# A change to a kernel

A Trainium2 kernel in Tile. Each change is traced through the code before it is run; then its result is given, and at the end why.

## The inputs

From the reference program:

~~~python
D_MODEL = 1024
BATCH = 1
SEQ = 2048
DEPTH = 1
DEC_BATCH = 1
DEC_SEQ = 2048
PAST_LEN = 128
HEAD_DIM = 64
A_HEADS = 8
A_KV_HEADS = 2
A_GROUP = A_HEADS // A_KV_HEADS
B_HEADS = 8
A_WIDTH = A_HEADS * HEAD_DIM
A_KV_WIDTH = A_KV_HEADS * HEAD_DIM
B_WIDTH = B_HEADS * HEAD_DIM
MIX_WIDTH = A_WIDTH + B_WIDTH
WINDOW = 128
A_BLOCK = 128
ROT_DIM = HEAD_DIM // 4
ROPE_THETA = 500000.0
GRID_W = 64
NA_ROWS_MAX = 8
NA_COLS = 16
NA_COL_BLOCK = 16
NA_KEY_COLS = 32
NA_N_COL_BLOCKS = GRID_W // NA_COL_BLOCK
PLE_DIM = 256
EPS = 1e-6
IN_WIDTHS = (A_WIDTH, A_KV_WIDTH, A_KV_WIDTH, A_WIDTH, B_WIDTH, B_WIDTH, B_WIDTH, B_WIDTH)
IN_WIDTH = sum(IN_WIDTHS)
IN_SPLITS = [int(v) for v in np.cumsum(IN_WIDTHS)[:-1]]
kernel_name = 'hymba_style_window_gqa_neighbourhood_encoder'
_drawn_inputs = setup_inputs
def setup_inputs(seed: int = 0) -> dict:
    key = jax.random.key(seed)
    ks = jax.random.split(key, 16)
    f32 = jnp.float32
    nrm = jax.random.normal
    return {
        'x_prompt': nrm(ks[0], (BATCH, SEQ, D_MODEL), f32),
        'x_sample': nrm(ks[1], (DEC_BATCH, DEC_SEQ, D_MODEL), f32),
        'p_prompt': nrm(ks[2], (DEPTH, BATCH, SEQ, PLE_DIM), f32),
        'p_sample': nrm(ks[3], (DEPTH, DEC_BATCH, DEC_SEQ, PLE_DIM), f32),
        'norm_w': 1.0 + 0.02 * nrm(ks[4], (DEPTH, D_MODEL), f32),
        'w_in': nrm(ks[5], (DEPTH, D_MODEL, IN_WIDTH), f32) * D_MODEL ** -0.5,
        'q_norm_a': 1.0 + 0.02 * nrm(ks[6], (DEPTH, HEAD_DIM), f32),
        'k_norm_a': 1.0 + 0.02 * nrm(ks[7], (DEPTH, HEAD_DIM), f32),
        'sink_a': 0.5 * nrm(ks[8], (DEPTH, A_HEADS), f32),
        'q_norm_b': 1.0 + 0.02 * nrm(ks[9], (DEPTH, HEAD_DIM), f32),
        'k_norm_b': 1.0 + 0.02 * nrm(ks[10], (DEPTH, HEAD_DIM), f32),
        'rpb_b': 0.1 * nrm(ks[11], (DEPTH, B_HEADS, 2 * NA_ROWS_MAX - 1, 2 * NA_COLS - 1), f32),
        'w_out': nrm(ks[12], (DEPTH, MIX_WIDTH, D_MODEL), f32) * MIX_WIDTH ** -0.5,
        'w_ple': nrm(ks[13], (DEPTH, PLE_DIM, D_MODEL), f32) * PLE_DIM ** -0.5,
        'w_ple_gate': nrm(ks[14], (DEPTH, D_MODEL, D_MODEL), f32) * D_MODEL ** -0.5,
    }
def setup_inputs(seed=0):
    import zlib
    import numpy as np
    out = dict(_drawn_inputs(seed))
    spreads = {}
    factors = {'norm_w': 8.0,
     'q_norm_a': 8.0,
     'k_norm_a': 8.0,
     'sink_a': 8.0,
     'q_norm_b': 8.0,
     'k_norm_b': 8.0,
     'rpb_b': 8.0,
     'p_prompt': 3.543,
     'p_sample': 3.551,
     'w_ple': 3.537,
     'w_ple_gate': 5.069}
    for name, (base, spread) in spreads.items():
        noise = np.random.default_rng([zlib.crc32(name.encode()), seed]).standard_normal(out[name].shape)
        drawn = base * np.exp(spread * noise) if base else spread * noise
        out[name] = jnp.asarray(drawn.astype(out[name].dtype))
    for name, factor in factors.items():
        out[name] = (out[name] * factor).astype(out[name].dtype)
    return out
~~~

## The kernel

This version passes the check below. Parts that the changes do not touch are left out, as marked.

~~~python
from contextlib import ExitStack
from functools import partial
from itertools import chain, islice
import numpy as np
import concourse.bass as bass
import concourse.tile as tile
from concourse import mybir
from concourse.masks import make_identity
F32 = mybir.dt.float32
F32R = mybir.dt.float32r
AF = mybir.ActivationFunctionType
ALU = mybir.AluOpType
AX = mybir.AxisListType
SEQ = 2048
DM = 1024
NT = SEQ // 128
KT = DM // 128
HD = 64
# ... lines 19 to 21 left out
COL_WIN = {0: (0, 24), 1: (8, 32), 2: (24, 32), 3: (40, 24)}
def window(b, cb):
    c0, nc_ = COL_WIN[cb]
    r0, wide, narrow = ROW_WIN[b]
    nr = wide if nc_ == 32 else narrow
    rows = 5 if nr == 15 else 4
# ... lines 28 to 32 left out
def query_rows(b, cb, j):
    r0, _, _, _, rows = window(b, cb)
    k0 = r0 + rows * j
    see = [r for r in range(8) if k0 - 7 <= min(max(8 * b + r - 4, 0), 24) <= k0 + rows - 1]
    return (see[0], max(see[-1] + 1, 4)) if see[0] == 0 else (min(see[0], 4), see[-1] + 1)
def bias_offsets():
    off, pos = {}, 0
    for b in (0, 1, 3):
        for cb in (0, 1, 3):
            _, nr, _, nc_, _ = window(b, cb)
# ... lines 43 to 45 left out
BIAS_OFF, BIAS_COLS = bias_offsets()
PSB = {"pj": 3, "sc": 3, "ms": 2}
PSM = {"pt": "sc"}
SB = 5
# ... lines 50 to 62 left out
TW = 512
# ... lines 64 to 78 left out
def emit(ctx, tc, io):
    nc = tc.nc
    dram = ctx.enter_context(tc.tile_pool(name="dram", bufs=1, space=bass.MemoryType.DRAM))
    cp = ctx.enter_context(tc.tile_pool(name="const", bufs=1))
    pp = ctx.enter_context(tc.tile_pool(name="psum", bufs=2, space=bass.MemoryType.PSUM))
    def ptile(shape, tag, name):
        tag = PSM.get(tag, tag)
        return pp.tile(shape, F32, tag=tag, name=name, bufs=PSB[tag])
    ident = cp.tile([128, 128], F32, tag="ident", name="ident")
# ... lines 88 to 94 left out
    hr_b = cp.tile([128, 2 * NT], F32, tag="hr_b", name="hr_b")
# ... lines 96 to 105 left out
    main = ctx.enter_context(tc.tile_pool(name="main", bufs=1))
# ... lines 107 to 128 left out
    jobs, hold, step = [], [0], [2]
    P = tc.keep_in_program_order
    def pump(n=1):
        for _, job in jobs[:n]:
# ... lines 133 to 140 left out
    def w_block(half, tag, j):
# ... lines 142 to 146 left out
        c0 = 1280 + 1024 * half + (512 if tag == "wb" else 0)
        return io["w_in"][128 * j:128 * j + 128, c0:c0 + 512]
    def load_w(half, tag):
        ws = []
        hold[0], step[0] = HOLD[tag], 4
        for j in range(KT):
            w = main.tile([128, 2, 512], F32R, tag=f"{tag}{j}", name=f"{tag}{j}", bufs=1)
            if (half, tag, j) in parts_d:
                nc.sync.dma_start(w.bitcast(F32), parts_d[half, tag, j])
            else:
                raw = w[:, 1].bitcast(F32)
                nc.sync.dma_start(raw, plain_d[half, tag, j])
                jobs.append((f"{tag}{j}", partial(split_w, w, raw, nw[:, j:j + 1], P)))
            ws.append(w)
        return ws
    pre, due = [], []
    def presplit(load):
        if load:
            if due:
                key, t, slot = due.pop()
                nc.sync.dma_start(parts_d[key], t[:, 0:2].bitcast(F32))
            if to_split:
                if not pre:
                    pre.extend([ap.tile([128, 4, 512], F32R, tag="raw", name="pre", bufs=1), 0])
                pre[1] += 1
                due.append((to_split.pop(0), pre[0], 2 + pre[1] % 2))
                key, t, slot = due[0]
                nc.sync.dma_start(t[:, slot].bitcast(F32), w_block(*key))
        elif due:
            key, t, slot = due[0]
            raw, sc = t[:, slot].bitcast(F32), nw[:, key[2]:key[2] + 1]
            if key[0] in ("p", "o"):
                behind(nc.scalar.copy(t[:, 0], raw))
                behind(nc.vector.tensor_tensor(out=t[:, 1], in0=raw, in1=t[:, 0].bitcast(F32), op=ALU.subtract))
            else:
                behind(nc.scalar.activation(t[:, 0], raw, AF.Copy, scale=sc))
                behind(nc.vector.scalar_tensor_tensor(out=t[:, 1], in0=raw, scalar=sc, in1=t[:, 0].bitcast(F32),
                                                      op0=ALU.mult, op1=ALU.subtract))
    def store_last():
        key, t, slot = due.pop()
        nc.sync.dma_start(parts_d[key], t[:, 0:2].bitcast(F32))
        pre.clear()
    def load_first(st, j, c, n):
        k = st.shape[1]
        nc.sync.dma_start(st[:, :, :n], io["w_in"][128 * j:128 * (j + k), c:c + n].rearrange("(j p) c -> p j c", p=128))
        return [st[:, i, :n] for i in range(k)]
    last_pe = []
    def pinned(ins):
        if last_pe:
            tc.add_manual_dep(ins.ins, last_pe.pop().name,
                              mybir.DependencyInfo(mybir.DependencyClass.NoSync, mybir.DependencyReason.DATA),
                              reason="tensor engine order")
        last_pe.append(ins.ins)
    def behind(ins):
        tc.add_manual_dep(ins.ins, last_pe[-1].name,
                          mybir.DependencyInfo(mybir.DependencyClass.NoSync, mybir.DependencyReason.DATA),
                          reason="behind the product")
    def mm(out, lhsT, rhs, start, stop):
        pinned(nc.tensor.matmul(out, lhsT, rhs, start=start, stop=stop))
    def tr(out, in_, eye=ident):
        pinned(nc.tensor.transpose(out, in_, eye))
    def project(ps, xr, w, cost):
        for k in range(KT):
# ... lines 210 to 223 stand in the diff
            yield
# ... lines 225 to 232 stand in the diff
            es = ap.tile([128, 4], F32, tag="es", name="es", bufs=3)
# ... lines 234 to 240 stand in the diff
        nc.gpsimd.tensor_tensor(out=g2, in0=gs.rearrange("p (h d) -> p h d", h=4),
                                in1=rd.unsqueeze(2).broadcast_to([128, 4, HD]), op=ALU.mult)
        sm["g2"] = g2.rearrange("p h d -> p (h d)")
        yield
    def split_q(pqt, q1, q2, part):
        a, z = 64 * part, 64 - 64 * part
        pin = P if part else lambda ins: ins
        pin(nc.scalar.copy(q1[part][a:a + 64], pqt[a:a + 64]))
        yield True
        pin(nc.vector.tensor_tensor(out=q2[part][a:a + 64], in0=pqt[a:a + 64], in1=q1[part][a:a + 64].bitcast(F32),
                                    op=ALU.subtract))
        nc.gpsimd.tensor_copy(q1[part][z:z + 64], q1[part][a:a + 64])
        yield True
# ... lines 254 to 260 left out
    def load_block(key, tag, bufs):
        kind, f, i = key
        staged[key] = main.tile([128, 512], F32, tag=tag, name="st" + kind, bufs=bufs)
        if kind == "n":
            s, t = divmod(f, NT)
            src = io["x_n"][s][128 * t:128 * t + 128]
        else:
            src = io["x_a"][f] if f < 2 * NT else io["x_b"][f % (2 * NT)]
        nc.sync.dma_start(staged[key], src[:, 512 * i:512 * i + 512])
    def load_next():
        key = next(loads, None)
        if key is not None:
            load_block(key, "stage", 2)
    xt, stats = {}, {}
    def split(f, i, pin=lambda ins: ins, low=nc.gpsimd):
        if f >= 6 * NT:
            return
        if i == 0:
            xt[f] = main.tile([128, 2, KT, 128], F32R, tag="xr", name="xr", bufs=2)
        raw = staged.pop(("x", f, i)).rearrange("p (k t) -> p k t", k=4)
        hi, lo = (xt[f][:, a, 4 * i:4 * i + 4] for a in range(2))
        pin(nc.scalar.copy(hi, raw))
        low.tensor_tensor(out=lo, in0=raw, in1=hi.bitcast(F32), op=ALU.subtract)
        if f > 1:
            load_next()
    def square(f, i):
# ... lines 287 to 293 left out
        sqr = nc.scalar.activation(xn, xn, AF.Square, accum_out=ssq[:, 10 + i:11 + i])
# ... lines 295 to 303 left out
    warm = ap.tile([128, 512], F32R, tag="ot", name="warm", bufs=2)
    nc.vector.memset(warm.bitcast(F32), 0.0)
    ps = ptile([128, 512], "ms", "pwarm")
    for i in range(8):
        mm(ps, warm[:, :128], warm, True, True)
    wx = big([128, KT, 2, 256], F32R, "wx")
    w_q, w_g = ([main.tile([128, 2, 512], F32R, tag=f"{t}{j}", name=f"{t}{j}", bufs=1) for j in range(KT)]
                for t in ("wa", "wb"))
    st = [main.tile([128, 4, 256], F32, tag="p_t", name="ws", bufs=3) for _ in range(2)]
    raws_x, raws_q, raws_g = [], [], []
    for i in range(2):
        load_block(("x", 0, i), "stage", 2)
        raws_x += load_first(st[0][:, 2 * i:2 * i + 2], 2 * i, 0, 256)
    for i in range(2):
        raws_x += load_first(st[1][:, 2 * i:2 * i + 2], 4 + 2 * i, 0, 256)
    for i in range(2):
        load_block(("x", 1, i), "s", SB)
    raws_q += load_first(main.tile([128, 2, 512], F32, tag="p_t", name="ws", bufs=3), 0, 256, 512)
    raw = ap.tile([128, 4, 512], F32, tag="raw", name="ws", bufs=1)
    raws_q += load_first(raw[:, 0:2], 2, 256, 512)
    for i in range(2):
        load_block(("n", 0, i), "s", SB)
    raws_q += load_first(raw[:, 2:4], 4, 256, 512)
    cs = main.tile([128, 2, NT, 16], F32, tag="s", name="cs", bufs=SB)
    nc.sync.dma_start(cs, io["rope"])
    rw = ap.tile([128, 4, 16], F32, tag="rw", name="rw")
    nc.sync.dma_start(rw, io["rope_w"].partition_broadcast(128))
    for i in range(2):
        split(0, i, low=nc.vector)
# ... lines 333 to 340 left out
    raws_q += load_first(main.tile([128, 2, 512], F32, tag="p_t", name="ws", bufs=3), 6, 256, 512)
# ... lines 342 to 347 left out
    blocks = [(half, tag, j) for half in range(2) for tag in ("wa", "wb") for j in range(KT)]
    parts_d = {(half, tag, j): dram.tile([128, 2, 512], F32, tag=f"sp_{half}{tag}{j}", name=f"sp_{half}{tag}{j}")
               for half, tag, j in blocks if half == 0 or tag == "wa" or j % 2 == 0}
    for half, tag, j in [("p", m, j) for m in range(2) for j in range(2)] + \
            [("o", name, j) for name in ("a11", "a12", "a22") for j in range(4)]:
        parts_d[half, tag, j] = dram.tile([128, 2, 512], F32, tag=f"sp_{half}{tag}{j}", name=f"sp_{half}{tag}{j}")
    to_split = list(parts_d)
    plain_d = {}
    for key in blocks:
        if key not in parts_d:
            plain_d[key] = dram.tile([128, 512], F32, tag="pl_%d%s%d" % key, name="pl_%d%s%d" % key)
            copies.append((plain_d[key], w_block(*key)))
# ... lines 360 to 366 stand in the diff
        nc.vector.tensor_tensor(out=tab[i // 2][:, i % 2], in0=cs[:, i % 2],
                                in1=rw[:, i].unsqueeze(1).broadcast_to([128, NT, 16]), op=ALU.mult)
    for j in (0, 2):
# ... lines 370 to 376 stand in the diff
    ks_a = big([128, 2, SEQ], F32R, "ks_a")
    vv = big([128, NT, 2, 2, HD], F32R, "vv")
    q2s = []
    for i in range(2):
        t = ap.tile([128, 2, 512], F32R, tag=f"q2{i}", name=f"q2{i}")
        nc.gpsimd.memset(t[64:128, 0].bitcast(F32), 0.0)
        nc.gpsimd.memset(t[0:64, 1].bitcast(F32), 0.0)
        q2s.append(t)
    ks_b, w_b, held = [], {}, {}
    v_d = {(half, s, cb): dram.tile([32, COL_WIN[cb][1], 4, 2, HD], F32, tag=f"v_d{half}{s}{cb}", name=f"v_d{half}{s}{cb}")
           for half in range(2) for s in range(2) for cb in range(4)}
    HS, HG, HN = {PX[0]: 0, PX[1]: 1}, {PG[0]: 0, PG[1]: 1}, {PN[0]: 0, PN[1]: 1}
    late = []
    last = {2 * NT - 2: 48, 4 * NT - 2: 24, 6 * NT - 2: 24}
    HX = {PB[0]: 0, PB[1]: 1}
    def keys_a(kt, t):
        pkt = ptile([128, 128], "ms", "pkt")
        tr(pkt, kt[:, 0:2, :].rearrange("p h d -> p (h d)"))
        c = slice(128 * t, 128 * t + 128)
        for e in range(2):
            a = 64 * e
            nc.scalar.activation(ks_a[a:a + 64, e, c], pkt[a:a + 64], AF.Copy, scale=wk[a:a + 64, 0:1])
        for e in range(2):
            a, z = 64 * e, 64 - 64 * e
            nc.vector.scalar_tensor_tensor(out=ks_a[z:z + 64, e, c], in0=pkt[a:a + 64], scalar=wk[a:a + 64, 0:1],
                                           in1=ks_a[a:a + 64, e, c].bitcast(F32), op0=ALU.mult, op1=ALU.subtract)
    def proj_a(f):
        s, t = divmod(f, NT)
        xr, ms, (ssq, ee) = xt.pop(f), ms_a[:, f:f + 1], stats.pop(f)
        ka = 22 if f in last else KA
        early = 1 < f < 2 * NT - 1
        pk = ptile([128, 256], "pj" if f > 1 else "sc", "pk")
        for i, c in enumerate(project(pk, xr, lambda k, b: wx[:, k, b, :], 112)):
# ... lines 410 to 412 left out
        P(nc.vector.tensor_scalar(out=ms, in0=ssq[:, 10:11], scalar1=ssq[:, 11:12], scalar2=1.0 / DM,
                                  op0=ALU.add, op1=ALU.mult))
        P(nc.vector.tensor_scalar(out=ee, in0=ms, scalar1=EPS, scalar2=EPS * EPS, op0=ALU.mult, op1=ALU.add))
        sq2 = ap.tile([128, 512], F32, tag="sq", name="sq2", bufs=2)
        nc.scalar.activation(sq2[:, :128], pk[:, 0:128], AF.Square)
        nc.vector.tensor_reduce(out=ssq[:, 8:10], in_=sq2[:, :128].rearrange("p (h d) -> p h d", d=HD),
                                op=ALU.add, axis=AX.X)
# ... lines 420 to 422 left out
        def values():
            P(nc.scalar.activation(vv[:, t, :, 0, :], pv, AF.Copy, scale=y[:, 10:11]))
            P(nc.vector.scalar_tensor_tensor(out=vv[:, t, :, 1, :], in0=pv, scalar=y[:, 10:11],
                                             in1=vv[:, t, :, 0, :].bitcast(F32), op0=ALU.mult, op1=ALU.subtract))
        def rope(v, n, tb):
            r = ap.tile([128, 2, 8, 16], F32, tag="vr_", name="r", bufs=2)
            cb_ = tab[tb][:, 0, t, :].unsqueeze(1).broadcast_to([128, n, 16])
            sb_ = tab[tb][:, 1, t, :].unsqueeze(1).broadcast_to([128, n, 16])
# ... lines 431 to 440 left out
        def keys():
# ... lines 442 to 463 left out
        sq = ap.tile([128, 512], F32, tag="sq", name="sq", bufs=2)
# ... lines 465 to 490 left out
        gs = ap.tile([128, 512], F32, tag="qg", name="gs", bufs=6)
        nc.scalar.activation(gs, pg, AF.Tanh, scale=y[:, 11:12])
        def gate():
            P(nc.vector.scalar_tensor_tensor(out=gs, in0=gs, scalar=1.0, in1=pg, op0=ALU.add, op1=ALU.mult))
        if 1 < f < 2 * NT - 2:
            late.append(gate)
        else:
            gate()
        held[f] = q, gs, y
# ... lines 500 to 504 left out
    def combine():
        for i in range(2):
            for j in range(4):
                r = ap.tile([128, 2, 1024], F32, tag="raw", name="raw", bufs=1)
                w = io[("w_out", "w_gate")[i]]
# ... lines 510 to 513 left out
                for out, a, b, op in ((a22, a21, a22, ALU.add), (a21, a11, a21, ALU.subtract),
                                      (a11, a22, a11, ALU.subtract), (a12, a12, a11, ALU.subtract)):
# ... lines 516 to 521 left out
    def regroup(s):
        c = slice(NT * s, NT * s + NT)
        nc.sync.dma_start(ms_d[s * SEQ:(s + 1) * SEQ].rearrange("(t p) -> p t", p=128), ms_a[:, c])
        rows = ms_d.rearrange("(r k c) -> r k c", k=4, c=16)
        regroups.extend((ms_b[:, i:i + 1], rows[8 * (i // 4):8 * (i // 4) + 8, i % 4, :].rearrange("r c -> c r"))
                        for i in range(NT * s, NT * s + NT))
    regroups = []
    def regroup_next():
        for dst, src in regroups[:2]:
            P(nc.sync.dma_start(dst, src))
        del regroups[:2]
    def stats_b(s):
        c = slice(NT * s, NT * s + NT)
        tc.keep_in_program_order(nc.vector.tensor_scalar(out=ep_b[:, c], in0=ms_b[:, c], scalar1=EPS,
                                                         scalar2=EPS * EPS, op0=ALU.mult, op1=ALU.add))
        nc.vector.tensor_scalar(out=ms_b[:, c], in0=ms_b[:, c], scalar1=EPS, scalar2=None, op0=ALU.add)
        rsqrt(ms_b[:, c], rs_b[:, c], NT)
        nc.vector.tensor_scalar_mul(hr_b[:, c], rs_b[:, c], 0.5)
    qrest = {}
# ... lines 541 to 599 stand in the diff
        return {"sc": sc, "pt": pt, "po": po, "fin": fin, "prep": lambda _: nxt(f) if kv else None,
                "den": lambda _: next(got["ex"]), "rest": lambda _: None if kv else next(qrest[f])}
    pending = []
    def keys_b(kt, b, cb):
        pkt = ptile([128, 2, 16, 8], "ms", "pktb")
        for i in range(2):
            tr(pkt[:, i].rearrange("p c r -> p (c r)"), kt[:, 2 * i:2 * i + 2, :].rearrange("p h d -> p (h d)"))
        for e in range(2):
            a, z = 64 * e, 64 - 64 * e
            hi, lo = (ks_b[e][p:p + 64, 8 * b:8 * b + 8, :, 16 * cb:16 * cb + 16].rearrange("p r i c -> p i c r")
                      for p in (a, z))
            nc.scalar.copy(hi, pkt[a:a + 64])
            nc.vector.tensor_tensor(out=lo, in0=pkt[a:a + 64], in1=hi.bitcast(F32), op=ALU.subtract)
    def proj_b(f):
        half, st = divmod(f - 2 * NT, 2 * NT)
        s, j = divmod(st, NT)
        b, cb = divmod(j, 4)
        if f < 2 * NT + 8:
            regroup_next()
        if not ks_b:
            ks_b.extend(big([128, 32, 2, 64], F32R, f"ks_b{e}") for e in range(2))
        w_qk, w_vg = w_b[half]
        xr = xt.pop(f)
        pk = ptile([128, 512], "pj", "pqk")
        for i, c in enumerate(project(pk, xr, lambda k, b: ready("wa", k, w_qk)[:, b, :], 215)):
            at = i + 24 if f in last else i
            if i == PD and f == 2 * NT + 9:
                stats_b(1)
            if at in HX:
                split(f + 1, HX[at])
# ... lines 630 to 632 left out
        sq = ap.tile([128, 512], F32, tag="sq", name="sqb", bufs=2)
        nc.scalar.activation(sq, pk, AF.Square)
        ssq = ap.tile([128, 8], F32, tag="ssq", name="ssqb", bufs=3)
        nc.vector.tensor_reduce(out=ssq, in_=sq.rearrange("p (h d) -> p h d", d=HD), op=ALU.add, axis=AX.X)
        vr = ap.tile([128, 8], F32, tag="vr", name="vrb", bufs=2)
        y = ap.tile([128, 8], F32, tag="y", name="yb", bufs=4)
        nc.vector.tensor_scalar(out=vr, in0=ssq, scalar1=1.0 / HD, scalar2=ep_b[:, st:st + 1],
                                op0=ALU.mult, op1=ALU.add)
# ... lines 641 to 643 left out
        def normed():
            for dst, c in ((kt, 4), (qg[:, 0], 0)):
                behind(nc.vector.tensor_tensor(out=dst, in0=pk[:, 64 * c:64 * c + 256].rearrange("p (h d) -> p h d", d=HD),
                                               in1=y[:, c:c + 4].unsqueeze(2).broadcast_to([128, 4, HD]), op=ALU.mult))
        yield 0, False
        pv = ptile([128, 512], "pj", "pvg")
        for i, c in enumerate(project(pv, xr, lambda k, b: ready("wb", k, w_vg)[:, b, :], 215)):
            if i + 24 in HX and f not in last:
                split(f + 1, HX[i + 24])
            if i == (PR if f not in last else 1):
# ... lines 654 to 662 left out
        v = ap.tile([128, 4, 2, HD], F32R, tag="sq", name="vb", bufs=2)
        vp = pv[:, 0:256].rearrange("p (h d) -> p h d", d=HD)
# ... lines 665 to 667 left out
        for w, (c0, ncol) in COL_WIN.items():
            lo, hi = max(c0, 16 * cb), min(c0 + ncol, 16 * cb + 16)
            if lo < hi:
                nc.sync.dma_start(v_d[half, s, w][8 * b:8 * b + 8, lo - c0:hi - c0].rearrange("r c h a d -> c r (h a d)"),
                                  v[8 * (lo - 16 * cb):8 * (hi - 16 * cb)].bitcast(F32).rearrange("p h a d -> p (h a d)"))
        gs = qg[:, 1].rearrange("p h d -> p (h d)")
        nc.scalar.activation(gs, pv[:, 256:512], AF.Tanh, scale=hr_b[:, st:st + 1])
        nc.vector.scalar_tensor_tensor(out=gs, in0=gs, scalar=1.0, in1=pv[:, 256:512], op0=ALU.add, op1=ALU.mult)
        held[f] = qg[:, 0], gs
        for _ in range(2 if f % 8 == 4 else 1):
            if next(combining, 0) == 0:
                combined.append(f)
        yield 0, False
    def prep_b(f):
        q = held[f][0]
        pqt = ptile([128, 256], "ms", "pqtb")
        for i in range(2):
            tr(pqt[:, 128 * i:128 * i + 128], q[:, 2 * i:2 * i + 2, :].rearrange("p h d -> p (h d)"))
        q1 = ap.tile([128, 2, 256], F32R, tag="q1", name="q1b", bufs=3)
        q1, q2 = [q1[:, e] for e in range(2)], [q2s[f % 2][:, e, :256] for e in range(2)]
        for e in range(2):
            a, z = 64 * e, 64 - 64 * e
            nc.scalar.activation(q1[e][a:a + 64], pqt[a:a + 64], AF.Copy, scale=wk[a:a + 64, 1:2])
            nc.vector.scalar_tensor_tensor(out=q2[e][a:a + 64], in0=pqt[a:a + 64], scalar=wk[a:a + 64, 1:2],
                                           in1=q1[e][a:a + 64].bitcast(F32), op0=ALU.mult, op1=ALU.subtract)
# ... lines 693 to 695 left out
    def unit_b(f):
        half, st = divmod(f - 2 * NT, 2 * NT)
        s, j = divmod(st, NT)
        b, cb = divmod(j, 4)
        _, gs = held[f]
        r0, nr, c0, ncol, rows = window(b, cb)
        kc, nch = rows * ncol, nr // rows
        n = nr * ncol
        if cb != 2:
            off, _ = BIAS_OFF[(row_type(b), col_type(cb))]
            if not bt:
                bt.append(big([128, 2, 4, 512], F32, "bias"))
            bt.append(bt[0][:, len(bt) % 2])
            nc.sync.dma_start(bt[-1][:, :, :n], io["bias"][half][:, off:off + 4 * n].rearrange("p (h n) -> p h n", h=4))
        bias = bt[-1]
        vw = [ap.tile([128, 4, 2 * HD], F32R, tag=("vp", "vr_")[j % 2], name="vw", bufs=3 - j % 2) for j in range(nch)]
        for j in range(nch):
            nc.sync.dma_start(vw[j][:kc].bitcast(F32).rearrange("p h d -> p (h d)"),
                              v_d[half, s, cb][r0 + rows * j:r0 + rows * j + rows]
                              .rearrange("r c h a d -> (r c) (h a d)"))
        sees = [query_rows(b, cb, j) for j in range(nch)]
        order = sorted(range(nch), key=lambda j: sees[j][1] - sees[j][0])
        at = [16 * sum(z - a for a, z in sees[:j]) for j in range(nch + 1)]
        sm, p_ts, got = sm_tiles(), [], {}
        def sc(h):
            ps = ptile([128, 512], "sc", "scb")
            for j, q in enumerate(qs[f]):
                mm(ps[:, :n].rearrange("p (r c) -> p r c", c=ncol), q[h % 2][:, 128 * (h // 2):128 * (h // 2) + 128],
# ... lines 724 to 730 stand in the diff
            pt = ptile([128, 512], "pt", "ptb")
            for j in order:
                c = at[j] - 16 * sees[j][0]
                tr(pt[:kc, c:c + 128], sm["s"][h][:, kc * j:kc * j + kc], rowwise)
            p_t = main.tile([128, 2, 512], F32R, tag="p_t", name="p_t", bufs=3)
            hi, lo, pf = p_t[:kc, 0, :at[-1]], p_t[:kc, 1, :at[-1]], pt[:kc, :at[-1]]
            nc.scalar.copy(hi, pf)
            nc.vector.tensor_tensor(out=lo, in0=pf, in1=hi.bitcast(F32), op=ALU.subtract)
            p_ts.append(p_t)
        def po(x):
            h = (0, 2, 1, 3)[x]
            e, i = h % 2, h // 2
            if i == 0:
                got["po"] = ptile([128, 2, 256], "ms", "pob")
            if x == 0:
                got["ot"] = ap.tile([128, 2, 2, 128], F32, tag="ot", name="otb", bufs=2)
            po, ot = got["po"], got["ot"]
            for j in order[::-1]:
                a, z = sees[j]
                mm(po[:, i, :].rearrange("p (a q) -> p a q", a=2)[:, :, 16 * a:16 * z], vw[j][:kc, h, :],
                   p_ts[x][:kc, :, at[j]:at[j + 1]], j == order[-1], j == order[0])
            if i == 1:
                a, z = 64 * e, 64 - 64 * e
                pq = po.rearrange("p i (a q) -> p i a q", a=2)
                nc.scalar.copy(ot[a:a + 64], pq[z:z + 64])
                nc.vector.tensor_tensor(out=ot[a:a + 64], in0=pq[a:a + 64], in1=ot[a:a + 64], op=ALU.add)
        def fin(_):
            pgt = ptile([128, 2, 128], "sc", "pgtb")
            for i in range(2):
                tr(pgt[:, i, :], sm["g2"][:, 128 * i:128 * i + 128], rowwise)
            o_t = ap.tile([128, 2, 128], F32, tag="o_t", name="o_tb", bufs=2)
            nc.gpsimd.tensor_tensor(out=o_t, in0=got["ot"][:, :, 0], in1=got["ot"][:, :, 1], op=ALU.add)
            nc.vector.tensor_tensor(out=o_t, in0=pgt, in1=o_t, op=ALU.mult)
            nc.sync.dma_start(ob_d[s][b, :, 2 * half:2 * half + 2, cb, :], o_t)
        return {"sc": sc, "pt": pt, "po": po, "fin": fin, "prep": lambda _: nxt(f), "exp": lambda _: next(got["ex"])}
    tiles = [(s, u) for s in range(2) for u in range(NU)]
    x1_d = [dram.tile([128, KT, TW], F32, tag=f"x1_d{n}", name=f"x1_d{n}") for n in range(len(tiles))]
    ple_d = [dram.tile([128, KT, TW], F32, tag=f"ple_d{n}", name=f"ple_d{n}") for n in range(len(tiles))]
    p_st, p_rs, early = {}, {}, {}
    def load_p(n):
        if n < len(tiles):
            s, u = tiles[n]
            p_st[n] = []
            for k in range(2):
                st = main.tile([128, TW], F32, tag="stage", name="p32", bufs=2)
                nc.sync.dma_start(st, io["p_t"][s][128 * k:128 * k + 128, TW * u:TW * u + TW])
                p_st[n].append(st)
    def split_p(n, later=False):
        t = p_rs[n] = main.tile([128, 2, 2, TW], F32R, tag="xr", name="p_r", bufs=2)
        def job(hi, lo, src):
            nc.scalar.copy(hi, src)
            nc.vector.tensor_tensor(out=lo, in0=src, in1=hi.bitcast(F32), op=ALU.subtract)
        for k, src in enumerate(p_st.pop(n)):
            todo = partial(job, t[:, k, 0], t[:, k, 1], src)
            if later:
# ... lines 786 to 791 stand in the diff
            keys = [(f"wa{2 * m + j}", ("p", m, j)) for m in range(2) for j in range(2)]
# ... lines 793 to 805 stand in the diff
            flush("p0")
            for k in range(2):
                w, c = early["p"][2 * (m // 4) + k], 128 * (m % 4)
                for i, (a, b) in enumerate(((0, 0), (0, 1), (1, 0))):
                    mm(ps, w[:, a, c:c + 128], p_rs[n][:, k, b], k == 0 and i == 0, k == 1 and i == 2)
                    yield 215
# ... lines 812 to 818 stand in the diff
    def nxt(f):
        if f + 1 < 6 * NT:
            qs[f + 1] = prep_a(f + 1) if f + 1 < 2 * NT else prep_b(f + 1)
    def filler(f):
        gen = proj_a(f) if f < 2 * NT else proj_b(f)
        for n, (cost, last_one) in enumerate(gen):
            if last_one:
                next(gen)
            elif hold[0] > 0:
                hold[0] -= 1
            elif n % step[0] == step[0] - 1:
                pump()
            yield cost
    def drain(gen, count=10 ** 9):
        for _ in range(count):
            if next(gen, None) is None:
                return
    first = [filler(0), filler(1)]
    for count, w, raws in ((24, (), ()), (24, w_q, raws_q), (10 ** 9, w_g, raws_g)):
        if w is w_q:
            for j in range(KT // 2, KT):
                split_w(w[j], raws[j], nw[:, j:j + 1])
            drain(first[0], 23)
            for j in range(KT):
                split_w(w_g[j], raws_g[j], nw[:, j:j + 1], P)
            drain(first[0], 1)
            drain(first[1], 24)
            continue
        for gen in first:
            if count > 24 and gen is first[1]:
                drain(gen, 18)
                nxt(-1)
            drain(gen, count)
    def paired(f, n):
        a, b = filler(f), filler(f + 1)
        half, w = (f - 2 * NT) // (2 * NT) + 1, []
        yield from islice(a, n)
        yield from islice(b, n)
        if half < 2:
# ... lines 858 to 863 stand in the diff
            load_p(0)
            split_p(0, True)
            hold[0] = 16
        yield from b
        if half < 2:
            w.append(load_w(half, "wb"))
        else:
            for name in ("a11", "a12", "a22"):
                load_early(name)
        w_b[half] = w
    stream = chain(*(paired(f, last[f]) if f in last else filler(f) for f in range(2, 6 * NT) if f - 1 not in last),
                   *(ple_ahead(n) for n in range(AHEAD)))
    drain(stream, 24)
# ... lines 877 to 879 left out
    for f in range(6 * NT):
# ... lines 881 to 888 left out
        for kv in range(2 if in_a else 1):
            unit = unit_a(f, kv) if in_a else unit_b(f)
            for part, now, act, i in PLAN_A if in_a else PLAN_B:
                at = (kv + part) / (2 if in_a else 1)
                while spent < at * total:
# ... lines 894 to 899 left out
        if f in (2 * NT - 1, 6 * NT - 1):
            for part, now, act, i in PLAN_A if in_a else PLAN_B:
# ... lines 902 to 913 left out
    with tc.tile_pool(name="c", bufs=1, reuse_waits="tile") as op:
        STEPS = ("a11", "a12", "s2", "s1", "s3", "a22", "s4")
        SLOT = {"s2": 0, "s3": 1, "s4": 2, "s1": 3}
# ... lines 917 to 970 left out
        pair = []
        def piece(m, k):
# ... lines 973 to 975 left out
            at = (4 * m + k) % 8
            if at in (3, 5):
                pair.append(main.tile([128, 2, 2, TW], F32R, tag="xr", name="opd", bufs=2))
            if at < 3:
                o = main.tile([128, 2, TW], F32R, tag="p_t", name="opd", bufs=3)
# ... lines 981 to 993 left out
        def product(m, mi):
            n, i = divmod(m, 7)
            w = ws[groups[n][0]][STEPS[i]]
            key = ("c" if i in (1, 4, 5) else "a", mi)
# ... lines 998 to 1000 left out
            ps, c = acc[key], 128 * mi
# ... lines 1002 to 1023 left out
        def result(n, i, mi, ps):
            stage, g = groups[n]
            h, t = ((0, 0), (0, 0), (1, 0), (1, 1), (1, 1), (1, 0), (0, 1))[i]
            first, final = i not in (1, 4, 5), i not in (0, 2, 3)
# ... lines 1028 to 1041 left out
            if not first:
                P(V.tensor_tensor(out=r, in0=ps, in1=r, op=ALU.add))
# ... lines 1044 to 1046 left out
            P(nc.scalar.activation(r, ps if first else r, AF.Tanh, scale=0.5))
            behind_tanh()
            ends.append((r, 2 * g + t, 4 * h + mi))
        ends = []
        def behind_tanh():
            if ends:
                r, n, m = ends.pop()
                P(nc.vector.scalar_tensor_tensor(out=r, in0=r, scalar=1.0, in1=loaded.pop(0), op0=ALU.add, op1=ALU.mult))
                P(nc.vector.scalar_tensor_tensor(out=r, in0=r, scalar=0.5, in1=loaded.pop(0), op0=ALU.mult, op1=ALU.add))
                load_x()
                load_x()
                s, u = divmod(n, 4)
                P(nc.sync.dma_start(io["y_t"][s].rearrange("(m p) t -> p m t", p=128)[:, m, TW * u:TW * u + TW], r))
# ... lines 1060 to 1063 left out
        for _ in range(4):
# ... lines 1065 to 1071 left out
        load_q(0, "s2")
        drain(rest)
        for _ in range(4):
# ... lines 1075 to 1077 left out
        for m in range(7 * len(groups)):
            n, i = divmod(m, 7)
            if i >= 3:
                load_raw(n + 1, i - 3)
            if n == 0:
                flush({2: "0s2", 3: "0s1", 4: "0s3", 6: "0s4"}.get(i))
            for mi in range(4):
                if (n == 0 and i in (1, 2, 3, 5)) or (n == n_o - 1 and i >= 3) or (n == n_o and i < 3):
                    pump()
                combos(n, i, mi)
                for k in range(2 * mi, 2 * mi + 2) if mi < 2 else ():
                    piece(m + 1, k)
                result(n, i, mi, product(m, mi))
            if n == n_o - 1:
                load_q(1, STEPS[i])
            elif n == n_o and i < 3:
# ... lines 1094 to 1101 stand in the diff
    ang = np.arange(SEQ, dtype=np.float32)[:, None] * inv[None, :]
    c, s = np.cos(ang).astype(np.float32), np.sin(ang).astype(np.float32)
    t = np.stack([np.concatenate([c, c], 1), np.concatenate([-s, s], 1)])
    return np.ascontiguousarray(t.reshape(2, NT, 128, 16).transpose(2, 0, 1, 3))
def _bias_index():
    parts = []
    qr, qc = np.arange(128) % 8, np.arange(128) // 8
    for b in (0, 1, 3):
        for cb in (0, 1, 3):
            r0, nr, c0, ncol, _ = window(b, cb)
            r, c = (8 * b + qr)[:, None], (16 * cb + qc)[:, None]
            kr = np.repeat(r0 + np.arange(nr), ncol)[None, :]
            kc = np.tile(c0 + np.arange(ncol), nr)[None, :]
            rs, cs = np.clip(r - 4, 0, 24), np.clip(c - 8, 0, 48)
            ok = (kr >= rs) & (kr < rs + 8) & (kc >= cs) & (kc < cs + 16)
            idx = np.clip(kr - r + 7, 0, 14) * 31 + np.clip(kc - c + 15, 0, 30)
            parts.append((idx, ok))
    return parts
def kernel(x_prompt, x_sample, p_prompt, p_sample, norm_w, w_in, q_norm_a, k_norm_a, sink_a,
# ... lines 1121 to 1123 left out
    f = lambda a: np.ascontiguousarray(np.asarray(a))
    xs = [f(x_prompt)[0], f(x_sample)[0]]
    w_in = f(w_in)[0]
    x_all = np.stack(xs)
    x_a = x_all.reshape(2, NT, 128, KT, 128).transpose(0, 1, 4, 3, 2).reshape(2 * NT, 128, DM)
    x_b = x_all.reshape(2, 4, 8, 4, 16, KT, 128).transpose(0, 1, 3, 6, 5, 4, 2).reshape(2 * NT, 128, DM)
    x_r = x_all.reshape(2 * NU, TW, KT, 128).transpose(0, 3, 2, 1)
    qcols = np.concatenate([np.arange(64) + 64 * h for h in (0, 4, 1, 5, 2, 6, 3, 7)])
    cols = [np.arange(512, 768), qcols, np.arange(768, 1280)]
    cols += [np.arange(256) + 1280 + 512 * i + 256 * h for h in range(2) for i in range(4)]
    w_in = w_in[:, np.concatenate(cols)]
    qa, ka, qb, kb = (f(a)[0] for a in (q_norm_a, k_norm_a, q_norm_b, k_norm_b))
    qk_norms = np.stack([np.concatenate([a, a]) for a in (qa, ka, qb, kb)], 1)
    sw = lambda a: np.concatenate([a[8:16], a[0:8]])
    rope_w = np.stack([qa[:16], sw(qa), ka[:16], sw(ka)])
    rpb = f(rpb_b)[0].reshape(8, 15 * 31)
    bias = []
    for half in range(2):
        cols = []
        for idx, ok in _bias_index():
            for h in range(4 * half, 4 * half + 4):
                cols.append(np.where(ok, rpb[h][idx], np.float32(NEG)))
        bias.append(np.concatenate(cols, 1))
    arrays = {
        "x_a": f(x_a), "x_b": f(x_b), "x_n": x_all, "x_r": f(x_r),
        "p_t": f(np.stack([f(p_prompt)[0, 0].T, f(p_sample)[0, 0].T])),
        "norm_w": f(f(norm_w)[0].reshape(KT, 128).T), "w_in": f(w_in),
        "qk_norms": f(qk_norms), "rope_w": f(rope_w), "sink": f(sink_a)[0], "bias": f(np.stack(bias)),
# ... lines 1152 to 1155 left out
    io = {n: nc.dram_tensor(n, a.shape, mybir.dt.from_np(a.dtype), kind="ExternalInput").ap() for n, a in arrays.items()}
    io["y_t"] = nc.dram_tensor("y_t", (2, DM, SEQ), F32, kind="ExternalOutput").ap()
# ... lines 1158 to 1162 left out
~~~

## The check

Each version is built for the chip and then run in the instruction-level simulator with its race detector on. The run must end, and the outputs must be finite and agree with the reference within bounds. A version can fail by a data race, a semaphore race, a deadlock, NaN or inf, wrong values, a read of memory that it has not written, or a refusal by the build. The simulator fills memory that was never written with NaN and refuses most reads of bytes that still belong to an earlier tile. Tile gives a tile its slot at its first write; tiles of one tag take their slots in the order in which the code first writes them, while other ready work may be reordered; a deadlock over slots is found when the kernel is built.

## Change 1, to the kernel above

~~~diff
--- before.py
+++ after.py
@@ -210,14 +210,15 @@
             for i, (a, b) in enumerate(((0, 0), (0, 1), (1, 0))):
                 mm(ps, xr[:, a, k, :], w(k, b), k == 0 and i == 0, k == KT - 1 and i == 2)
                 yield cost, k == KT - 1 and i == 2
-    def softmax(i, ps, n, bias, sm):
-        s = main.tile([128, 512], F32, tag="s", name="s", bufs=SB)
-        nc.vector.tensor_tensor_reduce(out=s[:, :n], in0=ps[:, :n], in1=bias, scale=1.0, scalar=-3.0e38,
+    def softmax(i, ps, n, bias, sm, s=None):
+        if s is None:
+            s = main.tile([128, 512], F32, tag="s", name="s", bufs=SB)[:, :n]
+        nc.vector.tensor_tensor_reduce(out=s, in0=ps[:, :n], in1=bias, scale=1.0, scalar=-3.0e38,
                                        op0=ALU.add, op1=ALU.max, accum_out=sm["mx"][:, i:i + 1])
         sm["s"].append(s)
     def sm_tiles():
         return {"s": [], **{k: ap.tile([128, 4], F32, tag=k, name=k, bufs=3) for k in ("mx", "nm", "den", "rd")}}
-    def exps(sm, n, fct, gs, sink=None):
+    def exps(sm, fct, gs, sink=None):
         mx, nm, den, rd, ss = (sm[k] for k in ("mx", "nm", "den", "rd", "s"))
         if sink is None:
             nc.vector.tensor_scalar_mul(nm, mx, -1.0)
@@ -225,8 +226,7 @@
         else:
             nc.vector.scalar_tensor_tensor(out=nm, in0=mx, scalar=-1.0, in1=sink[1], op0=ALU.mult, op1=ALU.min)
         for n_, i in enumerate((0, 2, 1, 3) if sink is None else range(4)):
-            ex = nc.scalar.activation(ss[i][:, :n], ss[i][:, :n], AF.Exp, bias=nm[:, i:i + 1],
-                                      accum_out=den[:, i:i + 1])
+            ex = nc.scalar.activation(ss[i], ss[i], AF.Exp, bias=nm[:, i:i + 1], accum_out=den[:, i:i + 1])
             if sink is None and n_ == 0:
                 P(ex)
         if sink is not None:
@@ -234,7 +234,12 @@
             nc.vector.tensor_tensor(out=es, in0=sink[0], in1=nm, op=ALU.add)
             nc.scalar.activation(es, es, AF.Exp)
             yield
-            nc.vector.tensor_tensor(out=den, in0=den, in1=es, op=ALU.add)
+            for half in range(2):
+                for e in range(2):
+                    rows = slice(64 * e, 64 * e + 64)
+                    nc.vector.tensor_tensor(out=rd[64 * half:64 * half + 64, e::2], in0=den[rows, half::2],
+                                            in1=es[rows, half::2], op=ALU.add)
+            den = rd
         nc.vector.reciprocal(out=rd, in_=den)
         nc.vector.tensor_scalar_mul(rd, rd, fct)
         g2 = ap.tile([128, 4, HD], F32, tag="g2", name="g2", bufs=2)
@@ -360,7 +365,12 @@
     sums = [dram.tile([4, 128, 4, 512], F32, tag=f"sums{i}", name=f"sums{i}") for i in range(2)]
     w_gate_c = copied(io["w_gate"], DM, 1024)
     snk = ap.tile([128, 2, 8], F32, tag="snk", name="snk")
-    nc.sync.dma_start(snk[:, 0, :], io["sink"].partition_broadcast(128))
+    snk_all = ap.tile([128, 8], F32, tag="snk_all", name="snk_all")
+    nc.sync.dma_start(snk_all, io["sink"].partition_broadcast(128))
+    for e in range(2):
+        rows = slice(64 * e, 64 * e + 64)
+        nc.vector.tensor_copy(snk[rows, 0].rearrange("p (a b) -> p a b", b=2),
+                              snk_all[rows, e::2].unsqueeze(2).broadcast_to([64, 4, 2]))
     nc.vector.tensor_scalar_mul(snk[:, 1, :], snk[:, 0, :], -1.0)
     tab = [ap.tile([128, 2, NT, 16], F32, tag="vp", name=f"tab{i}", bufs=3) for i in range(2)]
     for i in range(4):
@@ -370,7 +380,7 @@
         raws_g += load_first(main.tile([128, 2, 512], F32, tag="p_t", name="ws", bufs=3), j, 768, 512)
     for j in range(4, KT):
         raws_g += load_first(ap.tile([128, 1, 512], F32, tag="qg", name="wg", bufs=6), j, 768, 512)
-    mask = ap.tile([128, 384], F32, tag="vp", name="mask", bufs=3)
+    mask = ap.tile([128, 320], F32, tag="vp", name="mask", bufs=3)
     nc.sync.dma_start(mask, io["band"])
     load_next()
     load_next()
@@ -541,59 +551,87 @@
     def prep_a(f):
         q = held[f][0]
         pqt = ptile([128, 512], "ms", "pqt")
+        halves = pqt.rearrange("p (r x e q) -> p r e x q", r=2, x=2, e=2)
         for i in range(4):
-            tr(pqt[:, 128 * i:128 * i + 128], q[:, 2 * i:2 * i + 2, :].rearrange("p h d -> p (h d)"))
+            tr(halves[:, i // 2, i % 2], q[:, 2 * i:2 * i + 2, :].rearrange("p h d -> p (h d)"),
+               ident.rearrange("p (x q) -> p x q", x=2))
         q1 = [ap.tile([128, 512], F32R, tag="q1", name="q1", bufs=3) for _ in range(2)]
         q2 = [q2s[f % 2][:, e] for e in range(2)]
         drain(split_q(pqt, q1, q2, 0))
         qrest[f] = split_q(pqt, q1, q2, 1)
         return q1, q2
+    p_rot = []
     def unit_a(f, kv):
         s, t = divmod(f, NT)
         _, gs, y = held[f]
-        k0, k1 = max(0, t - 1), min(NT, t + 2)
-        n = 128 * (k1 - k0)
-        m0 = 128 * (k0 - t + 1)
-        sm, prs, got = sm_tiles(), [], {}
+        left, right = t > 0, t < NT - 1
+        span = [(0 if left else 128 - 64 * half, 320 if right else 256 - 64 * half) for half in range(2)]
+        sm, pairs, prs, got = sm_tiles(), [], [], {}
         def sc(i):
+            pair, half = divmod(i, 2)
+            a, z = span[half]
+            c0, n = 128 * t - 128 + 64 * half, z - a
+            if half == 0:
+                pairs.append(ap.tile([128, 640], F32, tag="ev", name="s2", bufs=3))
+                if not right:
+                    nc.gpsimd.memset(pairs[pair][:, 256:320], 0.0)
             ps = ptile([128, 512], "sc", "sc")
             for j, q in enumerate(qs[f]):
-                mm(ps[:, :n], q[kv][:, 128 * i:128 * i + 128], ks_a[:, kv, 128 * k0:128 * k1], j == 0, j == 1)
-            softmax(i, ps, n, mask[:, m0:m0 + n], sm)
+                mm(ps[:, :n], q[kv][:, 128 * i:128 * i + 128], ks_a[:, kv, c0 + a:c0 + z], j == 0, j == 1)
+            softmax(i, ps, n, mask[:, a:z], sm, pairs[pair][:, 320 * half + a:320 * half + z])
             if i == 3:
-                got["ex"] = exps(sm, n, y[:, 11:12], gs[:, 256 * kv:256 * kv + 256],
+                got["ex"] = exps(sm, y[:, 11:12], gs[:, 256 * kv:256 * kv + 256],
                                  (snk[:, 0, 4 * kv:4 * kv + 4], snk[:, 1, 4 * kv:4 * kv + 4]))
                 next(got["ex"])
         def pt(j):
-            if j >= k1 - k0:
-                return
-            pt = ptile([128, 4, 128], "pt", "pt")
-            for i in range(4):
-                tr(pt[:, i, :], sm["s"][i][:, 128 * j:128 * j + 128])
-            pr = main.tile([128, 2, 512], F32R, tag="p_t", name="pr", bufs=3)
-            pf = pt.rearrange("p h q -> p (h q)")
-            nc.scalar.copy(pr[:, 0], pf)
-            nc.vector.tensor_tensor(out=pr[:, 1], in0=pf, in1=pr[:, 0].bitcast(F32), op=ALU.subtract)
+            pt = ptile([128, 512], "pt", "pt")
+            r, c = slice(0, 128), slice(0, 512)
+            if j == 2:
+                r, c = slice(0 if right else 64, 128 if left else 64), slice(0, 256)
+                for pair in range(2):
+                    tr(pt[:r.stop, 128 * pair:128 * pair + 128], pairs[pair][:, 256:256 + r.stop])
+            else:
+                if j == 1:
+                    c = slice(0 if left else 256, 512 if right else 256)
+                for x in range(c.start // 128, c.stop // 128):
+                    half, pair = divmod(x, 2)
+                    col = ((128, 384), (0, 512))[j][half]
+                    tr(pt[:, 128 * x:128 * x + 128], pairs[pair][:, col:col + 128])
+            if not p_rot:
+                p_rot.extend(main.tile([128, 2, 512], F32R, tag="p_t", name="pr", bufs=3) for _ in range(3))
+                nc.gpsimd.memset(p_rot[2][64:128, :, 0:256].bitcast(F32), 0.0)
+                nc.gpsimd.memset(p_rot[2][0:64, :, 256:512].bitcast(F32), 0.0)
+            pr = p_rot[j]
+            parts = [(r, c, c)] if j < 2 else \
+                [(slice(64 * x, 64 * x + 64), c, slice(256 * x, 256 * x + 256)) for x, there in enumerate((right, left)) if there]
+            for r, c, to in parts:
+                nc.scalar.copy(pr[r, 0, to], pt[r, c])
+            for r, c, to in parts:
+                nc.vector.tensor_tensor(out=pr[r, 1, to], in0=pt[r, c], in1=pr[r, 0, to].bitcast(F32), op=ALU.subtract)
             prs.append(pr)
         def po(j):
             if j == 0:
                 got["po"] = ptile([128, 512], "ms", "po")
-            if j < k1 - k0:
-                v = vv[:, k0 + j, kv].rearrange("p a d -> p (a d)")
+            first, second = slice(0, 256), slice(256, 512)
+            steps = ([(0, slice(0, 512))], [(-1, first)] * left + [(1, second)] * right,
+                     [(1, first)] * right + [(-1, second)] * left)[j]
+            for d, c in steps:
+                v = vv[:, t + d, kv].rearrange("p a d -> p (a d)")
                 for i in range(2):
-                    mm(got["po"], v, prs[j][:, i], j == 0 and i == 0, k0 + j == k1 - 1 and i == 1)
+                    mm(got["po"][:, c], v, prs[j][:, i, c], j == 0 and i == 0, j == 2 and i == 1 and d == steps[-1][0])
         def fin(_):
             pgt = ptile([128, 2, 128], "sc", "pgt")
             for i in range(2):
                 tr(pgt[:, i, :], sm["g2"][:, 128 * i:128 * i + 128])
             ot = ap.tile([128, 2, 128], F32, tag="ot", name="ot", bufs=2)
-            ph2 = got["po"].rearrange("p (i e q) -> p e i q", e=2, q=128)
+            ph2 = got["po"].rearrange("p (x i e q) -> p e x i q", x=2, i=2, e=2)
+            oh = ot.rearrange("p i (x q) -> p x i q", x=2)
             for e in range(2):
                 a, z = 64 * e, 64 - 64 * e
-                nc.scalar.copy(ot[a:a + 64], ph2[z:z + 64, e])
+                nc.scalar.copy(oh[a:a + 64], ph2[z:z + 64, e])
             for e in range(2):
                 a = 64 * e
-                nc.vector.tensor_tensor(out=ot[a:a + 64], in0=ph2[a:a + 64, e], in1=ot[a:a + 64], op=ALU.add)
+                nc.vector.tensor_tensor(out=oh[a:a + 64], in0=ph2[a:a + 64, e], in1=oh[a:a + 64], op=ALU.add)
             nc.vector.tensor_tensor(out=ot, in0=pgt, in1=ot, op=ALU.mult)
             nc.sync.dma_start(oa_d[s].rearrange("(i p) q -> p i q", p=128)[:, 2 * kv:2 * kv + 2, 128 * t:128 * t + 128],
                               ot)
@@ -724,7 +762,7 @@
                    ks_b[h % 2][:, r0:r0 + nr, h // 2, c0:c0 + ncol], j == 0, j == 1)
             softmax(h, ps, n, bias[:, h, :n], sm)
             if h == 3:
-                got["ex"] = exps(sm, n, hr_b[:, st:st + 1], gs)
+                got["ex"] = exps(sm, hr_b[:, st:st + 1], gs)
                 next(got["ex"])
         def pt(x):
             h = (0, 2, 1, 3)[x]
@@ -786,6 +824,7 @@
                 jobs.append((f"p{n}", todo))
             else:
                 todo()
+    coming = []
     def load_early(name):
         early[name] = []
         if name == "p":
@@ -793,13 +832,18 @@
         else:
             tag, j0 = {"a11": ("wa", 4), "a12": ("wb", 0), "a22": ("wb", 4)}[name]
             keys = [(f"{tag}{j0 + j}", ("o", name, j)) for j in range(4)]
-        for tag, key in keys:
+        coming.extend((name, *key) for key in keys)
+    def load_coming(n=1):
+        for name, tag, key in coming[:n]:
             w = main.tile([128, 2, 512], F32R, tag=tag, name=tag, bufs=1)
             nc.sync.dma_start(w.bitcast(F32), parts_d[key])
             early[name].append(w)
+        del coming[:n]
     def ple_ahead(n, tail=False):
         load_p(n + 1)
         for m in range(KT):
+            if m % 2:
+                load_coming()
             ps = ptile([128, TW], "pj", "pple")
             if m == 5 and n + 1 < len(tiles):
                 split_p(n + 1)
@@ -812,7 +856,7 @@
             if tail:
                 ev = main.tile([128, TW], F32, tag="s", name="ev", bufs=SB)
             else:
-                ev = ap.tile([128, TW], F32, tag=("ev", "sq")[m // 2 % 2], name="ev", bufs=2)
+                ev = ap.tile([128, TW], F32, tag=("ev", "sq")[m // 2 % 2], name="ev", bufs=3 - m // 2 % 2)
             P(nc.scalar.copy(ev, ps))
             nc.sync.dma_start(ple_d[n][:, m], ev)
     qs = {}
@@ -858,6 +902,7 @@
             w.append(load_w(half, "wa"))
         else:
             load_early("p")
+            load_coming(4)
             hold[0], step[0] = HOLD["wa"], 2
         yield from a
         if half == 2:
@@ -1094,8 +1139,8 @@
                 flush("1" + STEPS[i + 4])
         behind_tanh()
 def _band():
-    q = np.arange(128)[:, None]
-    k = np.arange(384)[None, :]
+    q = np.arange(128)[:, None] % 64
+    k = np.arange(320)[None, :]
     return np.where((k >= q) & (k <= q + 256), 0.0, NEG).astype(np.float32)
 def _rope():
     inv = np.power(500000.0, -np.arange(0, 16, 2, dtype=np.float64) / 16).astype(np.float32)
~~~

### Trace

1. The hunks, in order.
   - `softmax` takes an optional destination `s`; `sm["s"]` now holds an access pattern already cut to width.
   - `exps` loses `n`. With a sink, `den + es` is written into `rd` through four 64-row adds.
   - `snk` is filled by two copies from the new tile `snk_all` [128,8].
   - `mask` shrinks from 384 to 320 columns.
   - `prep_a` permutes the columns of the bank `pqt`.
   - `unit_a` uses `pairs` (tag `ev`, [128,640], 3 buffers), three permanent tiles `p_rot` (tag `p_t`), and new `pt`, `po` and `fin` indices.
   - `load_early` only queues; `load_coming` does the loads.
   - The other `ev` user gets `bufs=3 - m // 2 % 2`.
   - `_band` is 320 wide with `q % 64`.

2. Unit b first. `s = main.tile([128, 512], ...)[:, :n]` gives the same bytes as before. `ss[i]` has width n, and `sm["s"][h][:, kc * j:kc * j + kc]` stays inside nr*ncol = n. This hunk changes no value for unit b.

3. Query layout. `"p (r x e q) -> p r e x q"` with i=0..3 writes head chunk i at columns 256*(i//2) + 128*x + 64*(i%2) + q. For i=3, x=1 this gives 256+128+64 = 448..511, the end of the 512-column bank. A 128-column chunk, `divmod(i, 2)` in `sc`, is thus (pair, half), with rows 64*e + q for head 2*pair+e. The moving operand is the identity viewed as [128,2,64], matching the output's [128,2,64], and the identity's columns (x q) go to strides 128 and 1. These are fp32 elements, so the paired-slot warning for narrow transposes does not apply. Each transpose clears the bank's bits, but nothing accumulates there. `split_q` copies all 512 columns unchanged, so the permutation holds.

4. Key spans. With t=0, `span` is (128,320) and (64,320); c0 is -128 and -64, so keys run 0..192 and 0..256. With t=7 both are (0,320): keys 768..1088 and 832..1152. With t=15: (0,256) and (0,192), c0 = 1792 and 1856, both ending at 2048. No access leaves `ks_a`. In the mask, key minus query is k-128-q, and `k >= q`, `k <= q + 256` gives -128..128. `mask[:, a:z]` has exactly n columns. The window is right.

5. Are all `pairs` columns that get transposed written? Half 0 lies at 0..320, half 1 at 320..640.
   - j=0 reads 128..256 and 384..512. At t=0 the writes are 128..320 and 384..640; at t=15, 0..256 and 320..512. Covered.
   - j=1 reads 0..128 only when `left` and 512..640 only when `right`. Covered.
   - j=2 reads 256..384 when `left`, otherwise 256..320. At t=15 columns 256..320 have no scores, but `nc.gpsimd.memset(pairs[pair][:, 256:320], 0.0)` fills them, and 320..384 is half 1. At t=0 only 256..320 is read, and it was written.
   
   No NaN enters a transpose.

6. Do transposed keys meet the right values? j=0: column 128 of half 0 is key 128t; column 384 is offset 64 in half 1, key 128t-64+64 = 128t. That matches d=0. j=1: column 0 is key 128t-128 (d=-1, first half), column 512 is offset 192, key 128t+128 (d=+1, second half). j=2: columns 256..320 are keys 128t+128..+192, landing on rows 0..64 of d=+1; columns 320..384 are keys 128t-64..128t, landing on rows 64..128 of d=-1. These agree with `steps`.

7. Is the unused half of `p_rot[2]` zero? The memsets cover rows 64..128 of columns 0..256 and rows 0..64 of columns 256..512, both parts. `parts` writes only the complementary blocks, so the zeros survive every unit. At t=0 only (rows 0..64, columns 0..256) is refreshed and `po` reads only `(1, first)`; stale data in the other block is not read. At t=15 the mirror case holds. `pt[r, c]` for t=15 reads rows 64..128, which the 128-row transpose wrote.

8. Accumulation in `po`. j=0, i=0 starts over all 512 columns, which sets bits on all of them; later 256-column products add where the bits are set, per the Trainium skill's PSUM page. `stop` falls on a narrower range than `start`, and that page says `last_mm` has no observable effect. `steps` for j=2 is non-empty at both edges. One bank, one start: the sums hold.

9. Can permanent `p_rot` tiles be overwritten early, or starve the tag? Three `p_t` slots exist and earlier holders are the weight raws, split before the main loop. `p_rot[2]` gets its slot first by its memset, then 0 and 1 at their copies. The next printed `p_t` user is `unit_b`'s `pt`, after the f=31 flush. Tile orders the next unit's copy after the product emitted earlier. Only if PLAN_A emitted `pt(j)` of the next unit before `po(j)` of the previous one would values change; PLAN_A is left out. The printed lines do not show such an order, so this remains a residual risk.

10. `pairs` slots. Two per unit from three: the next unit's second pair waits for the previous first pair, freed by its `pt(2)`. Formerly four `s` tiles of five made the next unit's second score wait for that same last transpose. The new wait comes one score later, so it is looser.

11. Denominator. `den[rows e, half::2]` picks pairs 0 and 1; out is `rd[64*half.., e::2]`, columns e and e+2, which are heads 2*pair+e with query rows restored. Both SBUF inputs start at 64e, the same quadrant, so the Trainium skill's hang condition for VectorE (two SBUF inputs starting in different quadrants) is not met; the shifted output is no input. All 128 rows by 4 columns of `rd` are written before `reciprocal`. `snk[e rows, 2a+b] = snk_all[2a+e]`, and slice 4kv gives head 4kv+2*pair+e. The sink agrees with the row layout.

12. `fin`. `"p (x i e q) -> p e x i q"` indexed by e gives [64,2,2,64], and `oh` is [64,x,i,q] with strides 64, 128, 1. Three free dimensions on a tensor_tensor also occur in `keys_b`'s `lo`, whose strides do not merge either. `pgt` has rows (e d), so heads match.

13. Late loads. `load_early("p")` queues four and `load_coming(4)` takes them at once. The 12 output parts are queued later; m = 1,3,5,7 loads four per `ple_ahead`, so three calls suffice. AHEAD and the consumer lines are left out, so no shortfall can be shown. Every load still writes its tile under `early[name]` in list order.

14. Space and tags. `ev` grows from 2×2048 to 3×2560 bytes, 3584 more, plus 32 for `snk_all`; `mask` lies in a tag sized by larger tiles. The total cannot be formed. The tag's printed buffer counts agree: for `ev`, m//2%2 = 0 gives 3, and `sq` keeps 2.

15. Forecast: no printed line yields a fault. The riskiest new access is `po` reading all 128 rows of `p_rot[2]`; the two one-time memsets together with `parts` close it. Order within PLAN_A, the value of AHEAD and the space total keep some doubt. A pass is expected.

Verdict before the run: it passes the check (chance of passing: 77 in 100).

### Result

The version passed the check. It also gave the right result on a Trainium2 chip.

## Why change 1 passed

A near version failed with a data race:

~~~text
PsumBankConflict: PSUM bank conflict (core 0): PE WRITE(po_1117) and the earlier PE WRITE(po_1117) both use PSUM bank 1, partitions 0-31, and nothing orders them: the earlier instruction is PE instruction #378 and engine PE is only synchronized with PE instructions through #359. PSUM collision: two Tensor Engine matmuls from different row tiles (stationary operands at SBUF partitions 0 and 64, tiling mode 64x128) write the same PSUM bank quadrant (partitions 0-127 and 0-127) without ordering. The PE array runs different row tiles of one tiling mode concurrently; on trn2 this is NRT error 1004 (PSUM_COLLISION) at 4 or more fp32 columns per matmul and silently wrong sums at 1-2 columns.
[cut]
~~~

From that version to this one (the hunks that bear on the fault; 3 others are left out):

~~~diff
--- before.py
+++ after.py
@@ -561,4 +561,5 @@
         qrest[f] = split_q(pqt, q1, q2, 1)
         return q1, q2
+    p_rot = []
     def unit_a(f, kv):
         s, t = divmod(f, NT)
@@ -586,37 +587,37 @@
             pt = ptile([128, 512], "pt", "pt")
             r, c = slice(0, 128), slice(0, 512)
-            if j < 2:
+            if j == 2:
+                r, c = slice(0 if right else 64, 128 if left else 64), slice(0, 256)
+                for pair in range(2):
+                    tr(pt[:r.stop, 128 * pair:128 * pair + 128], pairs[pair][:, 256:256 + r.stop])
+            else:
                 if j == 1:
                     c = slice(0 if left else 256, 512 if right else 256)
                 for x in range(c.start // 128, c.stop // 128):
                     half, pair = divmod(x, 2)
-                    col = (128, 384)[half] if j == 0 else (0, 512)[half]
+                    col = ((128, 384), (0, 512))[j][half]
                     tr(pt[:, 128 * x:128 * x + 128], pairs[pair][:, col:col + 128])
-            else:
-                r, c = slice(0 if right else 64, 128 if left else 64), slice(0, 256)
-                for pair in range(2):
-                    tr(pt[:r.stop, 128 * pair:128 * pair + 128], pairs[pair][:, 256:256 + r.stop])
-            pr = main.tile([128, 2, 512], F32R, tag="p_t", name="pr", bufs=3)
-            nc.scalar.copy(pr[r, 0, c], pt[r, c])
-            nc.vector.tensor_tensor(out=pr[r, 1, c], in0=pt[r, c], in1=pr[r, 0, c].bitcast(F32), op=ALU.subtract)
+            if not p_rot:
+                p_rot.extend(main.tile([128, 2, 512], F32R, tag="p_t", name="pr", bufs=3) for _ in range(3))
+                nc.gpsimd.memset(p_rot[2][64:128, :, 0:256].bitcast(F32), 0.0)
+                nc.gpsimd.memset(p_rot[2][0:64, :, 256:512].bitcast(F32), 0.0)
+            pr = p_rot[j]
+            parts = [(r, c, c)] if j < 2 else \
+                [(slice(64 * x, 64 * x + 64), c, slice(256 * x, 256 * x + 256)) for x, there in enumerate((right, left)) if there]
+            for r, c, to in parts:
+                nc.scalar.copy(pr[r, 0, to], pt[r, c])
+            for r, c, to in parts:
+                nc.vector.tensor_tensor(out=pr[r, 1, to], in0=pt[r, c], in1=pr[r, 0, to].bitcast(F32), op=ALU.subtract)
             prs.append(pr)
         def po(j):
             if j == 0:
                 got["po"] = ptile([128, 512], "ms", "po")
-            def part(x, i, d, rows, cols, at=None, last=False):
-                at = cols.start if at is None else at
-                mm(got["po"][:, at:at + cols.stop - cols.start], vv[rows, t + d, kv].rearrange("p a d -> p (a d)"),
-                   prs[x][rows, i, cols], x == 0 and i == 0, last)
-            full, low, high = slice(0, 128), slice(0, 64), slice(64, 128)
             first, second = slice(0, 256), slice(256, 512)
-            if j == 0:
+            steps = ([(0, slice(0, 512))], [(-1, first)] * left + [(1, second)] * right,
+                     [(1, first)] * right + [(-1, second)] * left)[j]
+            for d, c in steps:
+                v = vv[:, t + d, kv].rearrange("p a d -> p (a d)")
                 for i in range(2):
-                    part(0, i, 0, full, slice(0, 512))
-            elif j == 2:
-                ends = [[(x, i, *how) for i in range(2)] for x, there, how in (
-                    (2, right, (1, low, first, 0)), (1, left, (-1, full, first)),
-                    (2, left, (-1, high, first, 256)), (1, right, (1, full, second))) if there]
-                for step in chain(*zip(*ends)):
-                    part(*step, last=step is ends[-1][1])
+                    mm(got["po"][:, c], v, prs[j][:, i, c], j == 0 and i == 0, j == 2 and i == 1 and d == steps[-1][0])
         def fin(_):
             pgt = ptile([128, 2, 128], "sc", "pgt")
~~~

The easiest place to break is `po`. The two corner blocks hold only 64 useful key rows each: rows 0–63 for `(1, first)` and rows 64–127 for `(-1, second)`.

The near version multiplied just those rows. Its `(2, right, (1, low, first, 0))` and `(2, left, (-1, high, first, 256))` used stationary operands `vv[rows, ...]` starting at partitions 0 and 64. Both wrote the one bank of `got["po"]`, in disjoint columns. The message names that pair of row tiles, tiling mode 64x128, bank 1, tile po_1117, earlier instruction #378. The later instruction's number is not printed, but in `po` only those products have such operands.

The rule is in the message and in the PSUM skill page: different row tiles of one tiling mode may not write one bank quadrant at once, and queue order alone does not separate them.

In the passing version `v = vv[:, t + d, kv]` and `prs[j][:, i, c]` span all 128 rows, so every `po` product uses the whole row range and no second row tile exists. The sum stays right because the two memsets on `p_rot[2]` keep the unused rows zero, `parts` writes only the complementary blocks, and the tiles persist, so those zeros are never lost to a new slot. The near version on a chip: not run.

The trace in hindsight. Steps 6 to 8 decided it: key offsets, the zero blocks and a single start in the bank were recounted and hold, and step 15 names the full-row read of `p_rot[2]` as the riskiest access. The trace valued that read for its zeros only; it never asked whether row tiles could collide in the `po` bank, which is what the full-row form prevents. Step 9 left PLAN_A open, step 13 AHEAD and step 14 the space total, all resting on left-out lines; the passing run settles these for this version.

To carry over. When a change multiplies only part of the key rows into a shared accumulator, compare the start partitions of all products into that PSUM bank: 64-row products of one tiling mode from partitions 0 and 64 collide there, even on disjoint columns, if they write the same bank quadrant and nothing orders them, while full-row products over zero-filled rows do not.
